# A change to a kernel

A Trainium2 kernel in raw Bass. Each change is traced through the code before it is run; then its result is given, and at the end why.

## The inputs

From the reference program:

~~~python
D_MODEL = 1024
BATCH = 1
SEQ = 1024
DEPTH = 2
N_A_LAYERS = DEPTH // 2
N_B_LAYERS = DEPTH - N_A_LAYERS
CHUNK = 128
SGU_WIDTH = D_MODEL
SGU_GROUPS = 8
SGU_GROUP_DIM = SGU_WIDTH // SGU_GROUPS
HEAD_DIM = 64
N_Q_HEADS = D_MODEL // HEAD_DIM
N_KV_HEADS = 4
Q_PER_KV = N_Q_HEADS // N_KV_HEADS
WINDOW = 128
BLOCK = WINDOW
D_FF = ((8 * D_MODEL // 3 + 255) // 256) * 256
CONV_WIDTH = 3
EPS = 1e-6
kernel_name = "yoco_gmlp_swa_sink_convffn"
_drawn_inputs = setup_inputs
def setup_inputs(seed: int = 0) -> dict:
    key = jax.random.key(seed)
    ks = jax.random.split(key, 20)
    def nrm(k, shape, scale):
        return jax.random.normal(k, shape, jnp.float32) * scale
    def gain(k, shape):
        return 1.0 + 0.1 * jax.random.normal(k, shape, jnp.float32)
    qd = N_Q_HEADS * HEAD_DIM
    return {
        "x": nrm(ks[0], (BATCH, SEQ, D_MODEL), 1.0),
        "a_norm": gain(ks[1], (N_A_LAYERS, D_MODEL)),
        "a_w_in": nrm(ks[2], (N_A_LAYERS, D_MODEL, 2 * SGU_WIDTH), D_MODEL ** -0.5),
        "a_v_norm": gain(ks[3], (N_A_LAYERS, SGU_WIDTH)),
        "a_w_s": nrm(ks[4], (N_A_LAYERS, SGU_GROUPS, CHUNK, CHUNK), CHUNK ** -0.5),
        "a_b_s": gain(ks[5], (N_A_LAYERS, SGU_GROUPS, CHUNK)),
        "a_w_out": nrm(ks[6], (N_A_LAYERS, SGU_WIDTH, D_MODEL), SGU_WIDTH ** -0.5),
        "f_norm": gain(ks[7], (DEPTH, D_MODEL)),
        "f_w_in": nrm(ks[8], (DEPTH, D_MODEL, 2 * D_FF), D_MODEL ** -0.5),
        "f_conv_w": nrm(ks[9], (DEPTH, CONV_WIDTH, 2 * D_FF), CONV_WIDTH ** -0.5),
        "f_conv_b": nrm(ks[10], (DEPTH, 2 * D_FF), 0.02),
        "f_w_out": nrm(ks[11], (DEPTH, D_FF, D_MODEL), D_FF ** -0.5),
        "kv_norm": gain(ks[12], (D_MODEL,)),
        "w_kv": nrm(ks[13], (D_MODEL, 2 * N_KV_HEADS * HEAD_DIM), D_MODEL ** -0.5),
        "k_norm": gain(ks[14], (HEAD_DIM,)),
        "b_norm": gain(ks[15], (N_B_LAYERS, D_MODEL)),
        "b_w_q": nrm(ks[16], (N_B_LAYERS, D_MODEL, qd), D_MODEL ** -0.5),
        "b_q_norm": gain(ks[17], (N_B_LAYERS, HEAD_DIM)),
        "b_sinks": nrm(ks[18], (N_B_LAYERS, N_Q_HEADS), 1.0),
        "b_w_o": nrm(ks[19], (N_B_LAYERS, qd, D_MODEL), qd ** -0.5),
    }
def setup_inputs(seed=0):
    import zlib
    import numpy as np
    out = dict(_drawn_inputs(seed))
    spreads = {}
    factors = {'f_conv_b': 3.245, 'k_norm': 3.597, 'b_norm': 3.514, 'b_q_norm': 3.514, 'b_sinks': 8.0}
    for name, (base, spread) in spreads.items():
        noise = np.random.default_rng([zlib.crc32(name.encode()), seed]).standard_normal(out[name].shape)
        drawn = base * np.exp(spread * noise) if base else spread * noise
        out[name] = __import__('jax').numpy.asarray(drawn.astype(out[name].dtype))
    for name, factor in factors.items():
        out[name] = (out[name] * factor).astype(out[name].dtype)
    return out
~~~

## The kernel

This version passes the check below. Parts that the changes do not touch are left out, as marked.

~~~python
from contextlib import ExitStack
import concourse.bass as bass
from concourse import mybir
P = 128
D = 1024
T = 1024
KT = D // P
NCH = T // P
HALF = T // 2
HD = 64
NKV = 4
QPK = 4
FF = 2816
FT = FF // P
PAIRS = FT // 2
HB = 1024
# ... lines 17 to 45 left out
SUB = 4 * P
# ... lines 47 to 52 left out
FW_IN = PLAIN_W + 7 * (QUADS - 2)
FW = FW_IN + STEPS
PROD_IN = PLAIN_P + 7 * (QUADS - 2)
PROD_F = PROD_IN + STEPS
COPIES = 8 + 2 * (QUADS - 2)
ADDS = 5 * (QUADS - 2)
# ... lines 59 to 67 left out
PLAIN_BANK = (((0, 1), (6, 7)), ((3, 4), (2, 1)))
PLAIN_AT = {(0, 0, 0): 1, (0, 1, 0): 2, (1, 0, 0): 3, (1, 1, 0): 4, (0, 0, 1): 5, (0, 1, 1): 6, (1, 0, 1): 7, (1, 1, 1): 8}
TOKENS_BESIDE = ((), (), (0,), (1,), (2,), (3,), (4, 5), (6, 7))
# ... lines 71 to 76 stand in the diff
OUT_TARGETS = (((0, 0, 1),), ((0, 0, 1),), ((1, 0, -1), (1, 4, 1)), ((1, 0, 1),), ((0, 4, 1),),
               ((0, 4, -1), (1, 4, -1)), ((1, 0, 1),))
OUT_ADDS = [(s, d, half, first + d, sign) for s in range(7) for d in range(4) for half, first, sign in OUT_TARGETS[s]]
# ... lines 80 to 84 left out
    return (T1, T3, T2, T4).index(t) * 4 + k + 1
def added(s, d):
    return max(i + 1 for i, a in enumerate(OUT_ADDS) if a[:2] == (s, d))
# ... lines 88 to 94 stand in the diff
    return m + 4 if m < TAIL - 1 else m + 3
def norm_at(norm):
    return norm // 2
# ... lines 98 to 100 left out
class Count:
    def __init__(self, start=0):
        self.start, self.n, self.i, self.stride, self.first = start, 0, None, 0, 0
    def add(self, k=1):
        self.n += k
        return self.now()
    def now(self, off=0):
        v = self.start + self.n + off
        return v if self.i is None else self.i * self.stride + v
    def some(self):
        return self.i is not None or self.start + self.n > 0
# ... lines 112 to 118 left out
def build(nc, x_t, w_av, w_au, w_ao, w_f_in, w_f_out, w_kv, w_q, w_o, w_s, b_s, params, c_dram, x_dram, out_t):
    ctx = ExitStack()
    with ctx:
        def sem(name):
            return ctx.enter_context(nc.semaphore(name))
        start = (nc.sbuf_base + 31) // 32 * 32
        plan = [0]
        ctx.enter_context(nc.sbuf_tensor("arena", [P, ARENA // 4], F32))
        def sb(name, shape, dt, at=None):
# ... lines 128 to 130 left out
            if at is not None:
# ... lines 132 to 136 left out
        xT = sb("xT", [P, 2, KT, HALF], F32)
# ... lines 138 to 141 left out
        nrm = sb("nrm", [P, 3, HB], F32)
        sqs = nrm[:, 1, :].rearrange("p (b t) -> p b t", b=2)
        acc = nrm[:, 2, :].rearrange("p (b t) -> p b t", b=2)
        w_at = plan[0]
        w_raw = sb("w_raw", [P, RING, HB], F32)
        raw_0 = sb("raw_0", [P, 4, SUB], F32, w_at)
        raw_1 = sb("raw_1", [P, 4, SUB], F32)
        fw_hi_2 = sb("fw_hi_2", [P, SUB], F32R)
        fw_lo_2 = sb("fw_lo_2", [P, SUB], F32R)
# ... lines 151 to 153 left out
        fw_hi_3 = sb("fw_hi_3", [P, 4, SUB], F32R, w_at)
        fw_lo_3 = sb("fw_lo_3", [P, 4, SUB], F32R)
# ... lines 156 to 164 left out
        blk_at = [at + 4 * 4 * HALF * n for n in range(14)]
        t_hi, t_lo, t_sum = {}, {}, {}
        for t, hi, lo in ((T1, 0, 12), (T4, 1, 13), (B22, 2, 5), (T2, 3, 6), (T3, 4, 7), (B11, 8, 10), (B21, 9, 11)):
            t_hi[t] = sb(f"t_hi_{t}", [P, 4, HALF], F32R, blk_at[hi])
            t_lo[t] = sb(f"t_lo_{t}", [P, 4, HALF], F32R, blk_at[lo])
            if t in (T1, T2, T3, T4):
                t_sum[t] = sb(f"t_sum_{t}", [P, 4, HALF], F32, blk_at[lo])
# ... lines 172 to 174 left out
        fw_hi_0 = sb("fw_hi_0", [P, 2, SUB], F32R, at + 14 * 4 * 4 * HALF)
        fw_lo_0 = sb("fw_lo_0", [P, 2, SUB], F32R)
        spare = plan[0]
        fw_hi_7 = sb("fw_hi_7", [P, SUB], F32R, spare)
        fw_lo_7 = sb("fw_lo_7", [P, SUB], F32R)
# ... lines 180 to 183 left out
        b11 = sb("b11", [P, PAIRS, HALF], F32, at)
        tail_hi_2 = sb("tail_hi_2", [P, SUB], F32R)
        b21 = sb("b21", [P, PAIRS, HALF], F32)
        b12 = sb("b12", [P, PAIRS, HALF], F32)
        a_sum = sb("a_sum", [P, PAIRS, SUB], F32)
        b22 = sb("b22", [P, PAIRS, HALF], F32)
        tail_hi = [sb(f"tail_hi_{n}", [P, SUB], F32R, at + (30 - 4 * n) * 1024) for n in range(2)] + [tail_hi_2]
        tail_lo = [sb(f"tail_lo_{n}", [P, SUB], F32R, at + (62 - 4 * n) * 1024) for n in range(3)]
# ... lines 192 to 194 left out
        raw = [raw_1, raw_0]
# ... lines 196 to 216 left out
        banks = ctx.enter_context(nc.psum_tensor("banks", [P, 8, HALF], F32))
        def flat(b0, n):
            return banks[:, b0:b0 + n, :].rearrange("p b t -> p (b t)")
        def z_part(q, r, h):
            return xT[:, 0, 4 * q + 2 * r + h, :]
# ... lines 222 to 225 left out
        def w_sum(n):
            return nrm[:, n // 2, n % 2 * SUB:(n % 2 + 1) * SUB]
        def weight(q, source):
            return raw[q][:, RAW[source], :] if source in RAW else w_sum(SUMS.index(source))
# ... lines 230 to 239 stand in the diff
        def t_f32(t, k):
            return t_sum[t][:, k, :]
        def twice(ap):
# ... lines 243 to 315 left out
        dve_step = sem("dve_step")
# ... lines 317 to 320 left out
        fw_ready = sem("fw_ready")
        prod_full = sem("prod_full")
        z_copied = sem("z_copied")
        z_added = sem("z_added")
        tap_first = sem("tap_first")
        taps_done = sem("taps_done")
# ... lines 327 to 333 stand in the diff
        token_summed = sem("token_summed")
        c_hi_done = sem("c_hi_done")
        c_ready = sem("c_ready")
# ... lines 337 to 344 left out
        block = ctx.enter_context(nc.Block())
        @block.sync
        def _(sp):
            use = [Count() for _ in range(RING)]
            def load(slot, src):
                n = use[slot]
                if n.some():
                    sp.wait_ge(w_ready[slot], n.now())
                sp.dma_start(w_raw[:, slot, :], src).then_inc(w_landed[slot], 16)
                n.add()
            sp.dma_start(par[:, :], params).then_inc(par_landed, 16)
            def x_load(half, *ks):
                tok = slice(half * HALF, (half + 1) * HALF)
                for k in ks:
                    sp.dma_start(xT[:, half, k, :], x_t[k * P:(k + 1) * P, tok]).then_inc(x_landed[half][k // 2], 16)
# ... lines 360 to 365 left out
            sp.dma_start(ug[:, 0, :], w_s).then_inc(ws_landed, 16)
            sp.dma_start(bs_bc[:, :, :].rearrange("p g t -> p (g t)"),
                         b_s.rearrange("(a n) -> a n", a=1).broadcast_to([P, HB])).then_inc(bs_landed, 16)
            def looped(first, trips, body, strides):
                with sp.Fori(first, first + trips) as i:
                    for c, st in zip(use, strides):
                        c.enter(i, st, first)
                    body(i)
                    for c in use:
                        c.leave(trips)
            def pairs(w, n):
                def body(i):
                    load(0, w[i * 2])
                    load(1, w[i * 2 + 1])
                looped(n[0], n[1], body, (1, 1))
# ... lines 381 to 383 left out
            def x_save(layer, half):
                for b in range(2):
                    sp.wait_ge(out_free[b], (BANKS_B if layer else BANKS_A) - (0 if half else KT // 2))
                sp.dma_start(x_dram[half].rearrange("p k t -> p (k t)"),
                             xT[:, half, :, :].rearrange("p k t -> p (k t)")).then_inc(x_saved[half], 16)
            def quad(q, src, splits=None):
                if splits is not None:
                    sp.wait_ge(fw_ready, splits)
                sp.dma_start(raw[q][:, :, :].rearrange("p b c -> p (b c)"), src).then_inc(raw_landed[q], 16)
# ... lines 393 to 396 left out
            def ffn(layer):
                w0, d0 = FW * layer - 6, FT * layer
                w2, p2 = FW * layer + FW_IN, PROD_F * layer + PROD_IN
                def store(i, r):
                    done = i * 2 + (d0 + 2 - r)
                    to = c_dram[bass.ds(i * 2 + (d0 + r), 1), :, :].rearrange("a p t -> (a p) t")
                    sp.wait_ge(c_done, done)
                    sp.dma_start(to, y_row(1, r)).then_inc(c_stored[r], 16)
# ... lines 405 to 416 stand in the diff
                    tile = d0 + kh * PAIRS
                    sp.dma_start(to[:, k0:k1, :], c_dram[tile + k0:tile + k1, :, half * HALF:(half + 1) * HALF]
                                 .rearrange("k p t -> p k t")).then_inc(b_landed[name][g], 16)
                def back(half, dh):
                    sp.dma_start(xT[:, half, 4 * dh:4 * dh + 4, :], x_dram[half][:, 4 * dh:4 * dh + 4, :]
                                 ).then_inc(x_back[half][dh], 16)
                def result(half, dt):
                    sp.wait_ge(f_added, f0 + final(half, dt))
                    sp.dma_start(out_t[dt * P:(dt + 1) * P, half * HALF:(half + 1) * HALF],
                                 xT[:, half, dt, :]).then_inc(out_stored, 16)
                base = layer * QUADS
                for s in range(RING):
                    sp.wait_ge(w_ready[s], use[s].now())
# ... lines 430 to 435 left out
                with sp.Fori(1, PAIRS - 1) as i:
                    quad(0, w_f_in[i * 2 + (base + 2)], i * 14 + (w0 + STEADY.index((0, "P3")) + 1))
                    store(i - 1, 1)
                    store(i - 1, 0)
# ... lines 440 to 446 stand in the diff
                sp.wait_ge(prod_full, p2 - 5)
                for r in range(2):
                    sp.wait_ge(c_stored[r], 16 * (PAIRS * layer + 8))
                tokens("b21", 0)
                sp.wait_ge(prod_full, p2 - 3)
# ... lines 452 to 505 stand in the diff
                            result(half, dt)
                    for dt in range(4):
                        result(1, dt)
            ffn(0)
            sp.wait_ge(fw_ready, FW)
# ... lines 511 to 516 left out
            sp.wait_ge(out_stored, 16 * 2 * KT)
        @block.gpsimd
        def _(pool):
# ... lines 520 to 537 left out
            def weight_sums(layer, i, q):
# ... lines 539 to 541 left out
                pool.wait_ge(fw_ready, i * 14 + (w0 + 7 * q - 2))
# ... lines 543 to 546 left out
                pool.wait_ge(fw_ready, i * 14 + (w0 + 7 * q))
# ... lines 548 to 557 left out
            def out_sums(layer):
                p2, w2 = PROD_F * layer + PROD_IN, FW * layer + FW_IN
                sums, s3s = 64 * layer, 32 * layer
                def block(g, b):
                    k0, k1 = TOKEN_GROUPS[g]
                    return w_f_out[layer * PAIRS + k0:layer * PAIRS + k1, :, b * SUB:(b + 1) * SUB].rearrange("k p c -> p k c")
                def tiles(to, g):
                    k0, k1 = TOKEN_GROUPS[g]
                    return to[:, k0:k1, :]
                pool.wait_ge(prod_full, p2 - 4)
# ... lines 568 to 573 stand in the diff
                    pool.wait_ge(fw_ready, w2 + 2 * PAIRS + TOKEN_GROUPS[g][1])
                    pool.wait_ge(a_summed[g], sums + 32)
                    nc.gpsimd.dma_start(tiles(a_sum, g), block(g, A11), accum_op=ALU.add).then_inc(a_summed[g], 16)
                def s3_second(g):
                    pool.wait_ge(s3_summed[g], s3s + 16)
                    nc.gpsimd.dma_start(tiles(b21, g), block(g, A21), accum_op=ALU.add).then_inc(s3_summed[g], 16)
                for g in range(3):
                    pool.wait_ge(token_summed, 4 * PAIRS * layer + 2 * PAIRS + TOKEN_GROUPS[g][1])
                    nc.gpsimd.dma_start(tiles(b21, g), block(g, A11)).then_inc(s3_summed[g], 16)
                    pool.wait_ge(fw_ready, w2 + 3 * PAIRS + TOKEN_GROUPS[g][1])
                    pool.wait_ge(a_summed[g], sums + 48)
                    nc.gpsimd.dma_start(tiles(a_sum, g), block(g, A12), accum_op=ALU.add).then_inc(a_summed[g], 16)
# ... lines 586 to 620 left out
            def v_lower(j, part):
                t = slice(4 * part, 4 * part + 4)
# ... lines 623 to 657 left out
        @block.scalar
        def _(act):
# ... lines 660 to 676 left out
            def loop(first, trips, counts, body):
                with act.Fori(first, first + trips) as i:
                    for c, st in counts:
                        c.enter(i, st, first)
                    body(i)
                    for c, st in counts:
                        c.leave(trips)
            def x_upper(half, k):
                act.wait_ge(x_landed[half][k // 2], 32)
                nc.scalar.activation(h_hi_a[:, k, half * HALF:(half + 1) * HALF], xT[:, half, k, :], ACT.Copy,
# ... lines 687 to 712 left out
            def rows_keep(half):
                act.wait_ge(r_full, half + 1)
                nc.scalar.activation(acc[:, half, :], banks[:, R_BANK[0][half], :], ACT.Copy).then_inc(rows_kept, 1)
            def v_gelu(s, cb):
                for n in range(NCH):
                    last = nc.scalar.activation(v_sb[:, n, cb * 256:(cb + 1) * 256],
                                                banks[:, 4 * s + n // 2, n % 2 * 256:(n % 2 + 1) * 256],
# ... lines 720 to 738 left out
            def vn_upper(n):
                act.wait_ge(vf_done, n)
                nc.scalar.activation(vn_hi[:, :, :], nrm[:, 0, :].rearrange("p (n c) -> p n c", c=P),
# ... lines 742 to 747 left out
            def mixed(g):
                act.wait_ge(mix_full, g_n.add())
                act.wait_ge(y_done, g_n.now())
                nc.scalar.activation(nrm[:, 1, :].rearrange("p (n t) -> p n t", t=P),
# ... lines 752 to 767 left out
            def y_upper(half, g):
                tok, n = slice(half * HALF, (half + 1) * HALF), slice(4 * half, 4 * half + 4)
# ... lines 770 to 818 left out
            def kv_upper(half, k):
                act.wait_ge(f_added, final(half, k))
                if half == 0 and k == 0:
                    act.wait_ge(c_ready, 5 * PAIRS)
                    act.wait_ge(fw_ready, FW_IN + TAIL)
                if half and k >= 5:
                    act.wait_ge(prod_full, PROD_F)
                nc.scalar.activation(h_hi_b[:, k, half * HALF:(half + 1) * HALF], xT[:, half, k, :],
                                     ACT.Copy).then_inc(h_hi_done, 1)
            def ffn(layer, norm):
                w0, p0, e0, m0 = FW * layer - 6, PROD_F * layer + 2, ADDS * layer - 10, COPIES * layer + 4
# ... lines 830 to 832 left out
                def upper(i, n, second=False):
                    q, p = STEADY[n % 14]
                    source = PRODUCTS[p][0]
                    if second and n < RING_F:
                        act.wait_ge(prod_full, PROD_F * layer + PRIOR[n])
                    else:
                        act.wait_ge(prod_full, i * 14 + (p0 + n - RING_F + 1))
# ... lines 840 to 844 left out
                def plain_copy(q, r, half):
                    act.wait_ge(prod_full, PROD_F * layer + 8 * half + (2 + 2 * q if half else 4 * q) + r + 3)
                    nc.scalar.activation(z_part(q, r, half), banks[:, PLAIN_BANK[q][half][r], :],
                                         ACT.Copy).then_inc(z_copied, 1)
                def copy(i, q, r, product):
                    act.wait_ge(prod_full, product)
                    act.wait_ge(taps_done, i * 4 + (k0 + 2 * q - 2 - r))
                    nc.scalar.activation(z_part(q, r, 0), banks[:, 3 * q, :], ACT.Copy).then_inc(z_copied, 1)
# ... lines 853 to 870 left out
                def body(i, more=True, second=False):
                    for q in range(2):
                        n = 7 * q
                        end = i * 14 + (p0 + n)
                        upper(i, n + 5, second)
                        tap(i - 1 + q, 1 - q, 0, q == 0 and second)
                        copy(i, q, 1, end + 1)
                        upper(i, n + 6, second)
                        if q == 0:
                            upper(i, 7)
                        elif more:
                            upper(i, 14)
                        if q:
                            silu(i, 1)
                        if second and q == 0:
                            silu(0, 1)
                            silu(0, 0)
                        copy(i, q, 0, end + 3)
                        for m in range(3):
                            if q == 0:
                                upper(i, 8 + m)
                            elif more:
                                upper(i, 15 + m)
                            elif m < 2:
                                out_upper(m)
                            else:
                                gated_upper(0)
                                gated_upper(1)
                            if q and m == 0:
                                silu(i, 0)
                        if q == 0:
                            upper(i, 11)
                        elif more:
                            upper(i, 18)
                        else:
                            out_upper(2)
                        tap(i, q, 1)
                w2 = FW * layer + FW_IN
                def out_upper(n):
# ... lines 910 to 912 left out
                    elif n == TAIL:
                        act.wait_ge(fw_ready, w2 + 5 * PAIRS + 3 + 1)
                    elif n >= TAIL + 3:
# ... lines 916 to 922 stand in the diff
                        act.wait_ge(a_summed[min(k // 4, 2)], 64 * layer + OUT_SUMMED[s])
                    nc.scalar.activation(out_slot(n)[0], out_weight(n), ACT.Copy).then_inc(fw_hi_done, 1)
                def gated_upper(n):
# ... lines 926 to 930 left out
                    if s in (0, 1, 6):
                        name = {0: "b21", 1: "b11", 6: "b22"}[s]
# ... lines 933 to 936 left out
                def out_phase():
# ... lines 938 to 941 left out
                    for m in range(1, STEPS):
# ... lines 943 to 945 left out
                        if n is not None and n < STEPS:
# ... lines 947 to 984 left out
                body(1, True, True)
                with act.Fori(2, PAIRS - 1) as i:
                    body(i)
                body(PAIRS - 1, False)
# ... lines 989 to 997 left out
            def head_squares(s):
                if heads.some():
                    act.wait_ge(hms_done, heads.now())
                nc.scalar.activation(nrm[:, 0:2, :].rearrange("p a n -> p (a n)"), flat(4 * s, 4),
# ... lines 1002 to 1039 left out
            def p_upper(m, off=0):
                st = slice(1 if m == 0 else 0, 2)
                act.wait_ge(pT_full, blk.now(off - 1))
                nc.scalar.activation(pT_hi[:, m % 2, st, :], banks[:, 2 + st.start:4, :],
                                     ACT.Copy).then_inc(pT_hi_done, 1)
            def o_upper(m, off=0):
                act.wait_ge(o_full, blk.now(off - 2))
                o_ps = banks[:, 7, :].rearrange("p (m e t) -> p m e t", m=2, e=2)
# ... lines 1048 to 1051 left out
            def v_upper(j, part):
                t = slice(4 * part, 4 * part + 4)
# ... lines 1054 to 1064 left out
            def core(j):
                for n in range(NCH):
                    block, more = NCH * j + n, j + 1 < NKV
                    if block >= 2:
                        p_upper((n - 2) % NCH)
                    if block >= 3:
                        o_upper((n - 3) % NCH)
                    if n + 1 < NCH or more:
# ... lines 1073 to 1079 left out
                    if n + 2 < NCH or more:
                        q_upper((block + 2) // NCH, (block + 2) % NCH)
# ... lines 1082 to 1093 left out
                    if more:
# ... lines 1095 to 1140 left out
        def _(dve):
# ... lines 1142 to 1190 left out
            def add_out(b, dt, half):
                dve.wait_ge(out_full[b], outs[b].add())
                x = xT[:, half, bass.ds(dt, 1), :].rearrange("p a t -> p (a t)")
                nc.vector.tensor_tensor(x, banks[:, 4 + b, :], x, ALU.add).then_inc(out_free[b], 1)
# ... lines 1195 to 1198 left out
            def x_lower(half, k):
                tok = slice(half * HALF, (half + 1) * HALF)
# ... lines 1201 to 1230 left out
            v_sq = nrm[:, 0:2, :].rearrange("p a (n c) -> p (a n) c", c=256)
# ... lines 1232 to 1248 left out
            vf = nrm[:, 0, :].rearrange("p (n c) -> p n c", c=P)
# ... lines 1250 to 1257 left out
            def mixed(g, s, between=nothing):
                dve.wait_ge(mix_gain, g_n.add())
                m = nrm[:, 1, :].rearrange("p (n t) -> p n t", t=P)
# ... lines 1261 to 1295 left out
            def y_lower(half, g):
                tok, n = slice(half * HALF, (half + 1) * HALF), slice(4 * half, 4 * half + 4)
# ... lines 1298 to 1313 left out
            def block_lower(layer, b):
                dve.wait_ge(fw_hi_done, FW * layer + b + 1)
                nc.vector.tensor_tensor(plain_lo[b], raw[b // 4][:, (0, 2, 1, 3)[b % 4], :], plain_hi[b].bitcast(F32),
                                        ALU.subtract).then_inc(fw_ready, 1)
            def scaled(layer, norm, half, k):
# ... lines 1319 to 1321 left out
                nc.vector.scalar_tensor_tensor(out=t_f32(((B11, B21), (B12, B22))[half][k // 4], k % 4),
                                               in0=xT[:, half, k, :], scalar=par[:, gain + k:gain + k + 1],
                                               in1=banks[:, R_BANK[norm][half], :],
# ... lines 1325 to 1357 left out
            def ffn(layer, norm, beside, ending):
                w0, p0, e0, m0 = FW * layer - 6, PROD_F * layer + 2, ADDS * layer - 10, COPIES * layer + 4
                d0, k0 = FT * layer, 2 * QUADS * layer
                w2, p2 = FW * layer + FW_IN, PROD_F * layer + PROD_IN
                conv = COL_CONV + layer * 8 * FT
                def lower(i, n):
                    q, p = STEADY[n % 14]
                    dve.wait_ge(fw_hi_done, i * 14 + (w0 + n + 1))
                    nc.vector.tensor_tensor(fw_lo[n % RING_F], weight(q, PRODUCTS[p][0]),
                                            fw_hi[n % RING_F].bitcast(F32), ALU.subtract).then_inc(fw_ready, 1)
                def u2(i, q, end):
                    dve.wait_ge(prod_full, end)
                    dve.wait_ge(z_copied, i * 4 + (m0 + 2 * q + 1))
                    nc.vector.tensor_tensor(z_part(q, 0, 1), banks[:, 3 * q + 1, :], z_part(q, 1, 0),
                                            ALU.subtract).then_inc(z_added, 1)
                def u3(i, q, end):
                    dve.wait_ge(prod_full, end)
                    nc.vector.tensor_tensor(z_part(q, 1, 1), banks[:, 3 * q + 1, :], z_part(q, 1, 0),
                                            ALU.subtract).then_inc(z_added, 1)
                def c22(i, q, end):
                    dve.wait_ge(prod_full, end)
                    dve.wait_ge(z_added, i * 10 + (e0 + 5 * q + 2))
                    nc.vector.tensor_tensor(z_part(q, 1, 1), z_part(q, 1, 1), banks[:, 3 * q + 2, :],
                                            ALU.subtract).then_inc(z_added, 1)
                def c21(i, q, end):
                    dve.wait_ge(prod_full, end)
                    nc.vector.tensor_tensor(z_part(q, 1, 0), banks[:, 3 * q + 1, :], z_part(q, 1, 0),
                                            ALU.subtract).then_inc(z_added, 1)
                def c12(i, q, end):
                    dve.wait_ge(prod_full, end)
                    nc.vector.tensor_tensor(z_part(q, 0, 1), banks[:, 3 * q + 2, :], z_part(q, 0, 1),
                                            ALU.subtract).then_inc(z_added, 1)
                def tap_1(i, q, r):
                    dve.wait_ge(tap_first, i * 4 + (k0 + 2 * q + 2 - r))
                    y, z = y_row(q, r), z_row(q, r)
                    link(nc.vector.scalar_tensor_tensor(
                        out=y[:, 1:T], in0=z[:, 0:T - 1],
                        scalar=par[:, bass.ds(i * 2 + (q * FT + r + conv + 2 * FT), 1)],
                        in1=y[:, 1:T], op0=ALU.mult, op1=ALU.add))
                def tap_2(i, q, r):
                    y, z = y_row(q, r), z_row(q, r)
                    nc.vector.scalar_tensor_tensor(
                        out=y[:, 2:T], in0=z[:, 0:T - 2],
                        scalar=par[:, bass.ds(i * 2 + (q * FT + r + conv), 1)],
                        in1=y[:, 2:T], op0=ALU.mult, op1=ALU.add).then_inc(taps_done, 1)
                def product(i, r):
# ... lines 1404 to 1411 stand in the diff
                        def split(s):
                            if q == 0 or s < 2:
                                lower(i, n + s + 5)
                            elif more:
                                lower(i, n + s + 5)
                            elif s == 3:
                                out_lower(0)
                            elif s == 4:
                                gated_lower(0)
                                out_lower(1)
                            elif s == 5:
                                gated_lower(1)
# ... lines 1424 to 1431 stand in the diff
                        tap_2(j, o, 1)
                        u2(i, q, end + 2)
                        split(2)
                        tap_1(j, o, 0)
                        split(3)
                        tap_2(j, o, 0)
                        u3(i, q, end + 4)
                        split(4)
                        if q == 0:
                            product(i - 1, 1)
                        c22(i, q, end + 5)
                        split(5)
                        if q == 0:
                            product(i - 1, 0)
                        c21(i, q, end + 6)
                        split(6)
                c0, f0 = STEPS * layer, 36 * layer
                def out_lower(n):
# ... lines 1450 to 1452 left out
                    dve.wait_ge(fw_hi_done, w2 + n + 1)
                    nc.vector.tensor_tensor(lo, out_weight(n), hi.bitcast(F32), ALU.subtract).then_inc(fw_ready, 1)
# ... lines 1455 to 1458 left out
                def token_sum(n):
                    s, k = n // PAIRS, n % PAIRS
                    g = min(k // 4, 2)
                    if s == 1:
                        dve.wait_ge(b_landed["b12"][g], 16 * (layer + 1))
                        nc.vector.tensor_tensor(b11[:, k, :], b12[:, k, :], b11[:, k, :],
                                                ALU.subtract).then_inc(token_summed, 1)
                    elif s == 2:
                        dve.wait_ge(b_landed["b22"][g], 16 * (layer + 1))
                        nc.vector.tensor_tensor(b11[:, k, :], b11[:, k, :], b22[:, k, :],
                                                ALU.subtract).then_inc(token_summed, 1)
                    elif s == 3:
                        nc.vector.tensor_tensor(b11[:, k, :], b11[:, k, :], b21[:, k, :],
                                                ALU.add).then_inc(token_summed, 1)
                    elif s == 4:
                        nc.vector.tensor_tensor(b12[:, k, :], b22[:, k, :], b12[:, k, :],
                                                ALU.subtract).then_inc(token_summed, 1)
                def out_add(s, d):
                    if d < 3:
                        dve.wait_ge(f_full, 21 * layer + 3 * s + d + 1)
                    else:
                        dve.wait_ge(prod_full, p2 + (s + 1) * PAIRS)
                    bank = (BANKS_U, BANKS_V)[s % 2][d]
                    for i, (s1, d1, half, dt, sign) in enumerate(OUT_ADDS):
                        if (s1, d1) == (s, d):
                            prior = [j + 1 for j in range(i) if OUT_ADDS[j][2:4] == (half, dt)]
                            if prior:
                                dve.wait_ge(f_added, f0 + prior[-1])
                            else:
                                dve.wait_ge(x_back[half][dt // 4], 16 * (layer + 1))
                            nc.vector.tensor_tensor(xT[:, half, dt, :], xT[:, half, dt, :], banks[:, bank, :],
                                                    ALU.add if sign > 0 else ALU.subtract).then_inc(f_added, 1)
                def out_phase():
                    i = PAIRS - 1
                    c12(i, 1, p2)
                    out_lower(3)
                    tap_1(i, 1, 1)
                    tap_2(i, 1, 1)
                    product(i, 1)
                    gated_lower(3)
                    out_lower(4)
                    tap_1(i, 1, 0)
                    gated_lower(4)
                    tap_2(i, 1, 0)
                    out_lower(5)
                    product(i, 0)
# ... lines 1505 to 1513 stand in the diff
                        if m >= TAIL:
                            beside(m - TAIL)
                    for d in range(4):
                        out_add(6, d)
# ... lines 1518 to 1537 left out
                lower(1, 0)
                lower(1, 1)
                for t in (T2, T3):
                    for k in range(4):
# ... lines 1542 to 1551 stand in the diff
                ending()
            def kv_lower(half, k):
                tok = slice(half * HALF, (half + 1) * HALF)
                if half == 0 and k == 0:
                    dve.wait_ge(fw_ready, FW_IN + TAIL)
# ... lines 1557 to 1573 left out
            def head_norm(s, dst):
                n = heads.add()
                dve.wait_ge(hsq_done, n)
                link(nc.vector.tensor_reduce(small[:, 1, :],
                                             nrm[:, 0:2, :].rearrange("p a (h d) -> p (a h) d", d=HD),
# ... lines 1579 to 1616 left out
            def p_lower(m, off=0):
                st = slice(1 if m == 0 else 0, 2)
                dve.wait_ge(pT_hi_done, blk.now(off - 1))
                nc.vector.tensor_tensor(pT_lo[:, m % 2, st, :], banks[:, 2 + st.start:4, :],
                                        pT_hi[:, m % 2, st, :].bitcast(F32), ALU.subtract).then_inc(pT_ready, 1)
            def o_lower(m, off=0):
                dve.wait_ge(o_hi_done, blk.now(off - 2))
                o_ps = banks[:, 7, :].rearrange("p (m e t) -> p m e t", m=2, e=2)
                for e in range(2):
                    part = slice(e * HD, (e + 1) * HD)
                    last = nc.vector.tensor_tensor(o_lo[part, :, m * P:(m + 1) * P], o_ps[part, :, e, :],
                                                   o_hi[part, :, m * P:(m + 1) * P].bitcast(F32), ALU.subtract)
# ... lines 1629 to 1638 left out
            def core(j):
                sinks = par[:, COL_SINK + j * QPK:COL_SINK + (j + 1) * QPK]
                dve.wait_ge(bias_done, grp.now())
                for n in range(NCH):
                    block, more = NCH * j + n, j + 1 < NKV
                    b0 = 1 if n == 0 else 0
                    dve.wait_ge(lg_full, blk.now(1))
                    if block >= 2:
                        dve.wait_ge(pT_full, blk.now(-1))
                    nc.vector.memset(small[:, 4, 28:29], 0.0)
                    for h in range(QPK):
                        last = nc.vector.tensor_tensor_reduce(
                            lg[:, n % 2, h, b0:2, :].rearrange("p b s -> p (b s)"),
                            banks[:, h // 2, h % 2 * 256:h % 2 * 256 + P * (2 - b0)],
# ... lines 1653 to 1658 left out
                    if block >= 2:
                        p_lower((n - 2) % NCH)
                    if block >= 3:
# ... lines 1662 to 1670 left out
                    if more and n == 7:
# ... lines 1672 to 1713 left out
        @block.tensor
        def _(pe):
            use = [Count() for _ in range(RING)]
            def loop(first, trips, counts, body):
                with pe.Fori(first, first + trips) as i:
                    for c, st in counts:
                        c.enter(i, st, first)
                    body(i)
                    for c, st in counts:
                        c.leave(trips)
            def mean(norm, half, added):
                pe.wait_ge(sq_added, added)
                for t in range(4):
                    mm = nc.tensor.matmul(banks[:, R_BANK[norm][half], t:t + 1], acc[:, half, t * P:(t + 1) * P],
# ... lines 1728 to 1822 left out
            def mix(g):
# ... lines 1824 to 1827 left out
                for n in range(NCH):
                    to = banks[:, 4 + n // 2, n % 2 * 256:(n % 2 + 1) * 256]
# ... lines 1830 to 1884 left out
            def ffn(layer, norm):
                w0, p0, e0, m0 = FW * layer - 6, PROD_F * layer + 2, ADDS * layer - 10, COPIES * layer + 4
                r0, f0 = 32 * layer, 16 * layer
                w2, p2 = FW * layer + FW_IN, PROD_F * layer + PROD_IN
                def plain(q, half, kh):
                    t = ((B11, B21), (B12, B22))[half][kh]
                    for r in range(2):
                        pe.wait_ge(fw_ready, FW * layer + 4 * q + 2 * kh + r + 1)
# ... lines 1893 to 1912 left out
                def part(n, q, p, k):
# ... lines 1914 to 1918 left out
                def operands(i, n):
                    pe.wait_ge(fw_ready, i * 14 + (w0 + n + 1))
# ... lines 1921 to 1938 left out
                def body(i):
                    for n in range(14):
                        q, p = STEADY[n]
                        operands(i, n)
                        if p == "P1":
                            pe.wait_ge(z_copied, i * 4 + (m0 + 2 * q - 2))
                        elif p == "P6":
                            pe.wait_ge(z_added, i * 10 + (e0 + 5 * q - 6))
                        elif p == "P2":
                            pe.wait_ge(z_copied, i * 4 + (m0 + 2 * q + 1))
                        elif p == "P7":
                            pe.wait_ge(z_added, i * 10 + (e0 + 5 * q + 1))
                        elif p == "P5":
                            pe.wait_ge(z_added, i * 10 + (e0 + 5 * q - 5))
                        elif p == "P4":
                            pe.wait_ge(z_added, i * 10 + (e0 + 5 * q + 2))
                        elif p == "P3":
                            pe.wait_ge(z_added, i * 10 + (e0 + 5 * q + 3))
                        for k in range(4):
                            mm = part(n, q, p, k)
                        mm.then_inc(prod_full, 1)
# ... lines 1960 to 1962 left out
                def out_step(n):
                    s, k = n // PAIRS, n % PAIRS
                    hi, lo = out_slot(n)
                    pe.wait_ge(fw_ready, w2 + n + 1)
# ... lines 1967 to 2005 left out
            def logits(n, off):
# ... lines 2007 to 2010 left out
                for h in range(QPK):
                    to = banks[:, h // 2, h % 2 * 256:(h % 2 + 1) * 256]
# ... lines 2013 to 2054 left out
            def core(j):
                for n in range(NCH):
                    block, more = NCH * j + n, j + 1 < NKV
# ... lines 2058 to 2104 left out
def kernel(**inputs):
# ... lines 2106 to 2151 left out
    result = run_bass_kernel_spmd(nc, [feeds], core_ids=[0])
    return np.ascontiguousarray(result.results[0]["out_t"].T).reshape(1, T, D)
~~~

## The check

Each version is built for the chip and then run in the instruction-level simulator with its race detector on. The run must end, and the outputs must be finite and agree with the reference within bounds. A version can fail by a data race, a semaphore race, a deadlock, NaN or inf, wrong values, a read of memory that it has not written, or a refusal by the build. The simulator fills memory that was never written with NaN and refuses most reads of bytes that still belong to an earlier tile. The race detector takes semaphore waits and drains, with what follows from them, as order. Queue order serves between TensorE's matmuls and transposes, except in the row-tile case below; on another engine it does not order a compute instruction's write after an earlier compute instruction's read, whatever the distance. It also counts as data races, when nothing orders them, two engines on one PSUM bank and 32-partition quadrant, reads included; two matmuls from different row tiles of one tiling mode into one bank and quadrant; and two Pool instructions in which different Q7 cores both read or both write the same 16 partitions, the cores being counted from each operand's start partition. A wait on an engine's compute instruction covers its earlier compute instructions. Most reads of SBUF or PSUM bytes last written under another tensor's name are refused, padding included.

## Change 1, to the kernel above

~~~diff
--- before.py
+++ after.py
@@ -71,6 +71,7 @@
 TAIL = 6 * PAIRS
 BANKS_U, BANKS_V = (0, 1, 6, 7), (2, 3, 4, 5)
 A12, A11, A21, A22 = range(4)
+DIRECT = 10
 OUT_STEPS = ("P2", "P1", "P5", "P6", "P4", "P7", "P3")
 OUT_DIRECT = {0: (0, A12), 1: (PAIRS, A11), 4: (2 * PAIRS, A22)}
 OUT_SUMMED = {2: 32, 3: 48, 6: 64}
@@ -88,7 +89,7 @@
 def final(half, dt):
     return max(i + 1 for i, a in enumerate(OUT_ADDS) if a[2:4] == (half, dt))
 def ring_uses(r, m):
-    return len([i for i in range(m) if i % 4 == r])
+    return len([i for i in range(m) if i % DIRECT == r])
 def split_at(m):
     if m == TAIL - 1:
         return None
@@ -230,10 +231,15 @@
         def out_slot(n):
             return (fw_hi[2 + n % 5], fw_lo[2 + n % 5]) if n < TAIL else (tail_hi[(n - TAIL) % 4],
                                                                           tail_lo[(n - TAIL) % 4])
+        def direct_slot(m):
+            r = m % DIRECT
+            if r < 4:
+                return raw_1[:, r, :]
+            return nrm[:, 2, (r - 4) * SUB:(r - 3) * SUB] if r < 6 else raw_0[:, r - 6, :]
         def out_weight(n):
             s, k = n // PAIRS, n % PAIRS
             if s in OUT_DIRECT:
-                return raw_1[:, (OUT_DIRECT[s][0] + k) % 4, :]
+                return direct_slot(OUT_DIRECT[s][0] + k)
             return b21[:, k, :] if s == 5 else a_sum[:, k, :]
         def out_token(n):
             return (b21, b11, b11, b11, b11, b12, b22)[n // PAIRS][:, n % PAIRS, :]
@@ -327,7 +333,7 @@
         silu_done = sem("silu_done")
         c_done = sem("c_done")
         c_stored = [sem(f"c_stored{r}") for r in range(2)]
-        d_landed = [sem(f"d_landed{s}") for s in range(4)]
+        d_landed = [sem(f"d_landed{s}") for s in range(DIRECT)]
         b_landed = {b: [sem(f"{b}_landed{g}") for g in range(3)] for b in ("b11", "b12", "b21", "b22")}
         a_summed = [sem(f"a_summed{g}") for g in range(3)]
         s3_summed = [sem(f"s3_summed{g}") for g in range(3)]
@@ -405,12 +411,11 @@
                 c0, f0 = STEPS * layer, 36 * layer
                 def direct(m):
                     first, block = OUT_DIRECT[(0, 1, 4)[m // PAIRS]]
-                    n = (0, 1, 4)[m // PAIRS] * PAIRS + m % PAIRS
-                    if m >= 4:
-                        prior = m - 4
+                    if m >= DIRECT:
+                        prior = m - DIRECT
                         sp.wait_ge(fw_ready, w2 + (0, 1, 4)[prior // PAIRS] * PAIRS + prior % PAIRS + 1)
-                    sp.dma_start(raw_1[:, m % 4, :], w_f_out[layer * PAIRS + m % PAIRS][:, block * SUB:(block + 1) * SUB]
-                                 ).then_inc(d_landed[m % 4], 16)
+                    sp.dma_start(direct_slot(m), w_f_out[layer * PAIRS + m % PAIRS][:, block * SUB:(block + 1) * SUB]
+                                 ).then_inc(d_landed[m % DIRECT], 16)
                 def tokens(name, g):
                     to, kh, half = {"b11": (b11, 0, 0), "b12": (b12, 0, 1), "b21": (b21, 1, 0), "b22": (b22, 1, 1)}[name]
                     k0, k1 = TOKEN_GROUPS[g]
@@ -440,7 +445,7 @@
                     quad(1, w_f_in[i * 2 + (base + 3)], i * 14 + (w0 + STEADY.index((1, "P3")) + 1))
                 i = PAIRS - 1
                 sp.wait_ge(fw_ready, i * 14 + (w0 + STEADY.index((0, "P3")) + 1))
-                for m in range(4):
+                for m in range(6):
                     direct(m)
                 store(i - 1, 1)
                 store(i - 1, 0)
@@ -452,54 +457,52 @@
                 for r in range(2):
                     sp.wait_ge(c_stored[r], 16 * (PAIRS * layer + 10))
                 tokens("b21", 1)
-                for m in (4, 5, 6):
+                sp.wait_ge(fw_ready, w2)
+                for m in range(6, DIRECT):
                     direct(m)
                 sp.wait_ge(prod_full, p2)
                 tokens("b11", 0)
-                direct(7)
-                direct(8)
+                direct(10)
                 store(i, 1)
-                direct(9)
-                direct(10)
+                direct(11)
                 store(i, 0)
-                direct(11)
+                direct(12)
+                direct(13)
                 for r in range(2):
                     sp.wait_ge(c_stored[r], 16 * PAIRS * (layer + 1))
                 tokens("b21", 2)
-                direct(12)
                 tokens("b11", 1)
-                direct(13)
+                direct(14)
                 tokens("b11", 2)
-                direct(14)
+                direct(15)
+                direct(16)
                 back(0, 0)
-                direct(15)
+                direct(17)
                 tokens("b12", 0)
-                direct(16)
-                tokens("b12", 1)
-                direct(17)
-                tokens("b12", 2)
                 direct(18)
                 direct(19)
-                tokens("b22", 0)
+                tokens("b12", 1)
                 direct(20)
                 direct(21)
+                tokens("b12", 2)
+                tokens("b22", 0)
+                direct(22)
                 tokens("b22", 1)
-                direct(22)
+                direct(23)
+                tokens("b22", 2)
                 back(1, 0)
-                direct(23)
                 back(1, 1)
-                direct(24)
-                tokens("b22", 2)
-                direct(25)
+                for m in range(24, 32):
+                    direct(m)
                 back(0, 1)
+                if layer:
+                    for dt in range(4):
+                        result(0, dt)
+                direct(32)
                 if layer == 0:
+                    sp.wait_ge(fw_ready, w2 + 4 * PAIRS + 8)
                     for n in range(2):
                         load(n, w_kv[n])
-                else:
-                    for dt in range(4):
-                        result(0, dt)
-                for m in range(26, 3 * PAIRS):
-                    direct(m)
                 if layer:
                     for half in range(2):
                         for dt in range(4, KT):
@@ -568,6 +571,7 @@
                 for g in range(3):
                     nc.gpsimd.dma_start(tiles(a_sum, g), block(g, A21)).then_inc(a_summed[g], 16)
                 for g in range(3):
+                    pool.wait_ge(fw_ready, w2 + 12 + 3 * g)
                     pool.wait_ge(a_summed[g], sums + 16)
                     nc.gpsimd.dma_start(tiles(a_sum, g), block(g, A22), accum_op=ALU.add).then_inc(a_summed[g], 16)
                 for g in range(3):
@@ -916,7 +920,8 @@
                         act.wait_ge(prod_full, p2 + n - 3)
                     if s in OUT_DIRECT:
                         m = OUT_DIRECT[s][0] + k
-                        act.wait_ge(d_landed[m % 4], 16 * (ring_uses(m % 4, 3 * PAIRS) * layer + m // 4 + 1))
+                        r = m % DIRECT
+                        act.wait_ge(d_landed[r], 16 * (ring_uses(r, 3 * PAIRS) * layer + m // DIRECT + 1))
                     elif s == 5:
                         act.wait_ge(s3_summed[min(k // 4, 2)], 32 * (layer + 1))
                     else:
@@ -1404,8 +1409,31 @@
                     dve.wait_ge(silu_done, i * 2 + (d0 + 2 - r))
                     dve.wait_ge(taps_done, i * 4 + (k0 + 4 - r))
                     nc.vector.tensor_tensor(y_row(1, r), y_row(1, r), y_row(0, r), ALU.mult).then_inc(c_done, 1)
-                def body(i, more=True, second=False):
-                    for q in range(2):
+                def second_quads():
+                    end = p0 + 14
+                    tap_1(0, 0, 1)
+                    tap_2(0, 0, 1)
+                    lower(1, 5)
+                    u2(1, 0, end + 2)
+                    tap_1(0, 0, 0)
+                    tap_2(0, 0, 0)
+                    u3(1, 0, end + 4)
+                    lower(1, 6)
+                    c22(1, 0, end + 5)
+                    tap_1(0, 1, 1)
+                    lower(1, 7)
+                    tap_2(0, 1, 1)
+                    c21(1, 0, end + 6)
+                    lower(1, 8)
+                    tap_1(0, 1, 0)
+                    lower(1, 9)
+                    tap_2(0, 1, 0)
+                    lower(1, 10)
+                    product(0, 1)
+                    lower(1, 11)
+                    product(0, 0)
+                def body(i, more=True, quads=(0, 1)):
+                    for q in quads:
                         n = 7 * q
                         end = i * 14 + (p0 + n)
                         j, o = i - 1 + q, 1 - q
@@ -1424,8 +1452,7 @@
                                 out_lower(2)
                             elif s == 6:
                                 gated_lower(2)
-                        if q or not second:
-                            c12(j, o, end)
+                        c12(j, o, end)
                         split(0)
                         tap_1(j, o, 1)
                         split(1)
@@ -1505,9 +1532,11 @@
                     for m in range(2, STEPS):
                         if 2 < m < STEPS - 2:
                             gated_lower(m + 2)
-                            token_sum(m + 2)
-                        if m >= PAIRS and 1 <= m % PAIRS <= 4:
-                            out_add(m // PAIRS - 1, m % PAIRS - 1)
+                        if m >= 4:
+                            token_sum(m - 4)
+                        late = 5 if m < 2 * PAIRS else 0
+                        if m >= PAIRS and 1 <= m % PAIRS - late <= 4:
+                            out_add(m // PAIRS - 1, m % PAIRS - late - 1)
                         n = split_at(m)
                         if n is not None and n < STEPS:
                             out_lower(n)
@@ -1542,10 +1571,8 @@
                         token_lower(layer, t, k)
                 for n in (2, 3, 4):
                     lower(1, n)
-                for r in (1, 0):
-                    tap_1(0, 0, r)
-                    tap_2(0, 0, r)
-                body(1, True, True)
+                second_quads()
+                body(1, True, (1,))
                 loop(2, PAIRS - 3, [(steps, 4)], body)
                 body(PAIRS - 1, False)
                 out_phase()
~~~

### Trace

1. The diff, hunk by hunk.
 - `DIRECT = 10`; `ring_uses` counts modulo 10.
 - `direct_slot(m)`: slots 0-3 in `raw_1`, 4-5 in `nrm[:, 2]`, 6-9 in `raw_0`; `out_weight` reads through it.
 - Ten `d_landed` semaphores; SP's `direct` waits on `m - 10`.
 - SP's output-phase order of `direct`, `tokens`, `back`, `result` changes; a wait on `w2 + 4 * PAIRS + 8` comes before the `w_kv` loads.
 - Pool: `pool.wait_ge(fw_ready, w2 + 12 + 3 * g)` before the A22 accumulate.
 - ACT: `d_landed` wait values.
 - DVE: `second_quads()` replaces the first half of `body(1, True, True)` and absorbs the four pair-0 taps of quad 0; `body` loses `second`; `token_sum(m - 4)` replaces `token_sum(m + 2)`; `out_add` runs five steps later for s=0.

2. Ring counts. There are 33 direct loads. Slots 0, 1 and 2 take 4 (0, 10, 20, 30 and so on), the others 3. For m=0, layer 1, ACT waits 16*(4+0+1)=80: 64 from layer 0 plus 16. For m=9, layer 1: 16*(3+1)=64, which is 48+16. For m=32, layer 0: slot 2, 16*4. A slot is reloaded only after `fw_ready` of its prior user, and DVE's lower follows ACT's upper. The counts agree.

3. First loads into the new slots. Does slot 6 overwrite live weights in `raw_0`, which is `raw[1]`? With i=10 and n=13, `fw_ready` is 140-6+14=148, equal to FW_IN with PLAIN_W=8. `sp.wait_ge(fw_ready, w2)` therefore covers the last `raw_0` lower. Slots 4 and 5 lie in `acc`; the seven products need four sums beyond the raw blocks, and `w_sum` of four sums reaches rows 0 and 1 only. The SUMS list itself is left out. The mean's read of `acc` lies far back on the chain to `fw_ready`.

4. Last reads before `w_kv` lands. `w_raw` slots 0 and 1 are 8 KiB and cover `raw_0`. The last loads in slots 6-9 are m=26..29, n=48..51; the last needs `fw_ready` w2+52. The added wait is w2+44+8=w2+52. It closes exactly. Slots 4 and 5 are last read at n=46 and 47, well before `beside` starts at m=66.

5. SP order as a possible cycle. `direct(10)` waits w2+1, `direct(13)` w2+4, `direct(15)` w2+6, `direct(16)` w2+7, `direct(22)` w2+13, `direct(31)` w2+22, `direct(32)` w2+45. DVE has made out_lower(5) before its last product, and out_lower(6) at m=2. `back(0, 0)` needs only w2+7, while DVE first needs it at m=17. `tokens("b12", 0)` needs w2+8, used at m=15. `back(1, *)` is issued after w2+14 and used at m=34. Layer 1's `result(0, dt)` needs s=1 adds, m=23..26, while `direct(32)` feeds n=54. No cycle.

6. Token sums. `token_sum(n)` now runs at m=n+4, after `gated_lower(n)` at m=n-2 and before `gated_lower(n + 11)` at m=n+9. For n=11 these are m=15, 9 and 20. The last needed, n=54, runs at m=58, so 44 counts still arrive. Pool's threshold 22+k1 still names the s=3 sums. Pool's new waits w2+12, 15, 18 precede n=22 and count only splits of direct weights.

7. Late adds. For s=0, m=17..20 gives d=0..3; s=1 runs at m=23..26. The `f_added` order is unchanged, and no printed wait reverses.

8. `second_quads`, compared with the removed order. Before, all four calls `tap_1(0, 0, r)`, `tap_2(0, 0, r)` finished ahead of the body, and `u2(1, 0, ...)` came inside it. Now the lines run:
 - `tap_1(0, 0, 1)`, `tap_2(0, 0, 1)`, `lower(1, 5)`
 - `u2(1, 0, end + 2)`
 - `tap_1(0, 0, 0)`, `tap_2(0, 0, 0)`

 Which bytes does `u2` write? `z_part(q, 0, 1)` with q=0 is `xT[:, 0, 1, :]`, the second 512 tokens of row r=0 of quad 0. `tap_1(0, 0, 0)` reads `z_row(0, 0)[:, 0:T - 1]`, tokens 0 to 1022 of that same row for pair 0. The body of `z_row` is left out, but plain copies put both halves of row (q, r) at `z_part(q, r, 0)` and `z_part(q, r, 1)`, and the taps span T=1024 tokens. They overlap.

9. Could a wait in `u2` hold it until the taps are done? It waits `prod_full` and `z_copied` at 4+m0+1, which is 9 in layer 0: eight plain copies and `copy(1, 0, 1)`. That copy waits `taps_done` 4+k0-2-1=k0+1, only `tap_2(0, 0, 1)`. Row r=0 is guarded by k0+2, on `copy(1, 0, 0)`, which `u2` does not await. Nothing deadlocks; `u2` executes ahead of the row-0 taps.

10. Does the steady body do the same? There the taps are of quad `o = 1 - q` while `u2` writes quad q, so the rows differ: for q=0, tiles 4-7 against tile 1. The new straight-line order loses that separation for its first two tap pairs.

11. Is the write ordered with the read? `tap_1(0, 0, 0)` waits `tap_first` at k0+2, an ACT increment; it says nothing of `u2`'s completion. `u2` increments `z_added`, on which DVE does not wait until `c22`. The link in `tap_1` comes after its read. The Trainium skill's VectorE page states that DRAIN does not make a same-engine read-after-write safe, and that AWS's compiler treats one as needing a semaphore. `c22` shows the convention: it waits `z_added` before reading what `u3` wrote. The u2 write and the tap read are unordered, in both layers. Even in queue order the taps would take pair 1's partial product, giving wrong values as well.

12. Other places in `second_quads`. `u3` writes tile 3, row r=1, whose taps ended earlier; `copy(1, 0, 1)` has waited on them. The `taps_done` order stays (0,0,1), (0,0,0), (0,1,1), (0,1,0). Lowers run 5 to 11 in order.

13. Weighing. The direct ring, its counts and the `w_kv` wait hold. The fault is `u2(1, 0)` ahead of the row-0 taps: an unordered write and read of `xT[:, 0, 1, :]`, present on every schedule. The detector should report it before the outputs are compared; the wrong values stand behind it. A data race is forecast.

Verdict before the run: it fails with a data race (chance of passing: 5 in 100).

### Result

The version failed with a data race.

~~~text
RaceCondition: Single-core race (core 0)
READ(xT_49) without proper synchronization with prior op WRITE(xT_49) which is DVE instruction #279, but this READ is only synchronized with DVE instructions through #277.
Prior Instruction I-4638 : DVE TensorTensor wait:S[z_copied]>=9 out=[dt.float32@xT_49_set+512:[[8192, 128], [1, 512]]] in=[dt.float32@banks_set+512:[[4096, 128], [1, 512]], dt.float32@xT_49_set+1024:[[8192, 128], [1, 512]]] op=AluOpType.subtract  update:S[z_added]++1
Current Instruction I-4640 : DVE TensorScalarPtr wait:S[tap_first]>=2 out=[dt.float32@xT_49_set+4097:[[8192, 128], [1, 1023]]] in=[dt.float32@xT_49_set:[[8192, 128], [1, 1023]], dt.float32@par_50_set+110:[[418, 128], [1, 1]], dt.float32@xT_49_set+4097:[[8192, 128], [1, 1023]]] op0=AluOpType.mult reverse0=False op1=AluOpType.add reverse1=False apply_transpose=False is_tensor_scalar_addr=False is_scalar_tensor_tensor=True is_tensor_tensor_scan=False negate_second_output=False  update:S[dve_step]++1
~~~

## Trying a fix

Steps 8 to 11 found it: I-4638 is `u2(1, 0, end + 2)`, DVE #279, `z_copied` >= 9; I-4640 is `tap_1(0, 0, 0)`, `tap_first` >= 2. A repair puts both row-0 taps before `u2` and a wait on `taps_done` for `tap_2`'s read, which queue order leaves open.

~~~diff
--- before.py
+++ after.py
@@ -1415,7 +1415,8 @@
                     tap_2(0, 0, 1)
                     lower(1, 5)
-                    u2(1, 0, end + 2)
                     tap_1(0, 0, 0)
                     tap_2(0, 0, 0)
+                    dve.wait_ge(taps_done, k0 + 2)
+                    u2(1, 0, end + 2)
                     u3(1, 0, end + 4)
                     lower(1, 6)
~~~

The taps read pair 0's row before `u2` overwrites its second half, and `taps_done` >= k0 + 2 covers both reads; earlier DVE taps alone bring that count, so no cycle arises. `u3` to `c21` keep their waits. The remaining risk lies behind the first message: the ring's slots in `nrm[:, 2]`, and the earlier `back` and `tokens` loads, touch ranges whose other users are partly left out. Their counts close, so a pass is likelier than not. Chance of passing: 83 in 100.

The patched version passed the check.

The run confirms that with the row-0 taps first and `u2` held at `taps_done` k0 + 2, no race remains in the simulator; the patched version was not run on a chip. The patch cures the fault. It gives up the change's start of `u2(1, 0)` ahead of the row-0 taps, while the row-1 quad-1 taps still follow it. The ring and the moved sums passed only together. No other printed place shows the slip.

## Why change 1 failed

By the checker's rule, off TensorE, accesses of two compute instructions to the same bytes, one of them a write, need an order from semaphore waits or drains, or from what follows from them; on DVE queue order does not supply it. Before the change all four quad-0 tap calls stood ahead of `body(1, True, True)`, and `u2` came inside it.

A chip would be harmed. By the code, even in strict order the taps would convolve pair 1's partial result. The Trainium skill's VectorE page adds that a DVE read directly after a DVE write can be stale without a semaphore.

The trace in hindsight. Steps 8 to 11 decided it, and they hold. Step 8 rested on the left-out `z_row`; the message settles it with a read of 1023 elements from `xT` offset 0. Step 3 rested on the left-out SUMS list and on reasoning about the mean's old read of `acc`. The patched version keeps the ring of ten, the `w2+52` wait, the moved token sums and the late adds, so the doubts of steps 2 to 7 are settled for the simulator only, and for these hunks together. The wrong values named behind the race were never compared, since the race was reported first; by the code the patched version does not have them, because `u2` now writes after the row-0 taps have read.

To carry over. When an unrolled first trip interleaves work on the next tile with leftover reads of the previous one, list for each moved write which rows its own waits release, and check that every later reader of those bytes belongs to the new data and that every earlier reader of the old data is ordered before the write.
